# A change to a kernel

A Trainium2 kernel in raw Bass. Each change is traced through the code before it is run; then its result is given, and at the end why.

## The inputs

From the reference program:

~~~python
D_MODEL = 1024
BATCH = 1
SEQ = 512
DEPTH = 1
DEC_BATCH = 8
DEC_SEQ = 8
PAST_LEN = 256
PAGE_SIZE = 128
D_A = 512
CONV_W = 31
N_HEADS = 8
N_KV = 2
GROUP = N_HEADS // N_KV
HEAD_DIM = 64
D_ATT = N_HEADS * HEAD_DIM
N_IDX_HEADS = 4
D_IDX = 64
TOPK_MAX = 256
N_BUCKETS = 32
MAX_DIST = 128
Q_BLOCK = 128
D_C = 512
N_CGROUPS = 8
CHUNK = 128
N_EXPERTS = 16
N_GROUPS = 4
EXPERTS_PER_GROUP = N_EXPERTS // N_GROUPS
TOP_K_EXPERTS = 2
D_EXPERT = 512
ALPHA = (2 * DEPTH) ** 0.25
BETA = (8 * DEPTH) ** -0.25
LN_EPS = 1e-5
SPLIT_SIZES = [2 * D_A, D_ATT, N_KV * HEAD_DIM, N_KV * HEAD_DIM, N_IDX_HEADS * D_IDX, D_IDX, N_IDX_HEADS, 2 * D_C, 3 * D_MODEL]
SPLIT_OFFSETS = [int(o) for o in np.cumsum(SPLIT_SIZES)[:-1]]
D_IN = int(sum(SPLIT_SIZES))
kernel_name = "hybrid_conv_dsa_gmlp_moe_step"
~~~

The reference program's inputs, by name, type and shape:

~~~text
x_prompt: float32 [1, 512, 1024]
x_sample: float32 [8, 8, 1024]
cache_k: float32 [1, 20, 128, 2, 64]
cache_v: float32 [1, 20, 128, 2, 64]
cache_kidx: float32 [1, 20, 128, 64]
state_conv: float32 [1, 8, 30, 512]
page_table: int32 [8, 2]
c_prompt: float32 [1, 1024]
c_sample: float32 [8, 1024]
w_ada: float32 [1, 1024, 6144]
b_ada: float32 [1, 6144]
w_in: float32 [1, 1024, 6212]
b_in: float32 [1, 6212]
conv_k: float32 [1, 31, 512]
conv_b: float32 [1, 512]
lnA_g: float32 [1, 512]
lnA_b: float32 [1, 512]
lnC_g: float32 [1, 512]
lnC_b: float32 [1, 512]
w_s: float32 [1, 8, 128, 128]
b_s: float32 [1, 8, 128]
w_pa: float32 [1, 512, 1024]
w_pb: float32 [1, 512, 1024]
w_pc: float32 [1, 512, 1024]
w_o: float32 [1, 1024, 1024]
ln1_g: float32 [1, 1024]
ln1_b: float32 [1, 1024]
ln2_g: float32 [1, 1024]
ln2_b: float32 [1, 1024]
rel_table: float32 [32, 8]
w_router: float32 [1024, 16]
router_bias: float32 [16]
w_e_gate: float32 [1, 16, 1024, 512]
w_e_up: float32 [1, 16, 1024, 512]
w_e_down: float32 [1, 16, 512, 1024]
~~~

## The kernel

This version passes the check below. Parts that the changes do not touch are left out, as marked.

~~~python
import math
from contextlib import ExitStack
import numpy as np
import concourse.bass as bass
from concourse import mybir
F32 = mybir.dt.float32
I32 = mybir.dt.int32
ALU = mybir.AluOpType
ACT = mybir.ActivationFunctionType
AX = mybir.AxisListType
P = 128
D = 1024
KT = D // P
SEQ, NB, ST = 512, 8, 8
NS = NB * ST
NTOK = SEQ + NS
NT = 5
HALF = NTOK // 2
# ... lines 19 to 21 left out
NJ = DA // P
# ... lines 23 to 29 left out
SLEN = 640
# ... lines 31 to 56 left out
SLOT = 4096
GATED_AT = SLOT + SLOT // 2
A_CON = 0
A_RING = K_N
A_MG = A_RING + 3 * SLOT
A_HT = A_MG + 8 * NTOK
# ... lines 63 to 67 left out
EXT = 30 + SEQ + NB * (30 + ST)
# ... lines 69 to 86 left out
A_X = A_UN
# ... lines 88 to 120 left out
A_Y = A_HET + 2 * DE
A_YR = A_MG
A_HEB = A_YR + 2 * max(BLOCKS_OF) * 256
A_HETB = A_HEB + 3 * P
assert A_HETB + 2 * P <= A_MG + 4 * D
A_GA = A_RING2
# ... lines 127 to 133 stand in the diff
    small = {0: [], 1: [("st", 0), ("st", 1)], 2: [("ws", 0), ("ws", 1), ("oh", 0), ("oh", 1), ("bd",)], 3: []}
    for j in range(NJ):
        plan += [("fm", n, j, h) for n in ("ag", "a") for h in range(2)] + small[j] + ([("ck",)] if j == 0 else [])
    plan += [("fm", "q", c, h) for c in range(NC) for h in range(2)]
    plan += [("ada", 4)]
    plan += [("fm", n, j, h) for n, j in (("k", 0), ("ki", 0), ("qi", 0), ("qi", 1)) for h in range(2)]
    plan += [("ada", 5), ("cvp",), ("ada", 6), ("cvs",)]
    for t in range(NT):
        plan += [("nat", "w", t)] + ([("kv", t // 2)] if t % 2 == 0 else [])
    plan += [("nat", "v", 0), ("kv", 3), ("nat", "v", 1), ("kv", 4), ("ada", 7), ("nat", "v", 2), ("nat", "v", 3), ("nat", "v", 4), ("ada", 8)]
    plan += [("nat", "u", 0), ("nat", "u", 1), ("lnA1", 0), ("ada", 9), ("nat", "u", 2), ("lnA1", 1), ("lnA2", 0), ("nat", "u", 3), ("ada", 10)]
    plan += [("lnA1", 2), ("lnA2", 1), ("nat", "u", 4), ("mix", 0), ("ada", 11), ("lnA1", 3), ("lnA2", 2), ("mix", 1), ("lnA1", 4), ("lnA2", 3)]
    plan += [("mix", 2), ("lnA2", 4), ("yc", 0), ("mix", 3), ("yc", 1), ("yc", 2)]
# ... lines 147 to 185 left out
    return plan, sides
def full_plan():
    plan, sides = make_plan()
    n = 0
    for x in "AC":
        for f in range(KT):
            for h in range(2):
                plan += [("gate", x, f, h), ("proj", x, f, h)] + sides[n]
                n += 1
    for f in range(KT):
        for h in range(2):
            plan += [("gate", "B", f, h)] + ([("pv", "s")] if (f, h) == (0, 0) else []) + [("proj", "B", f, h)]
    for t in range(4):
        plan += [("wo", t, 0)]
        if t >= 2:
            plan += [("cum", t - 2)]
        if t >= 3:
            plan += [("near", t - 3)]
        if t:
            plan += [("h2T", t - 1, 0), ("h2T", t - 1, 1), ("rt", t - 1)]
        plan += [("wo", t, 1)]
    plan += [("wo", 4, 0), ("wo", 4, 1), ("near", 1), ("h2T", 3, 0), ("h2T", 3, 1), ("cum", 2), ("rt", 3), ("h2T", 4, 0), ("h2T", 4, 1), ("rt", 4)]
# ... lines 208 to 222 left out
class Banks:
# ... lines 224 to 226 left out
    def tile(self, key):
        return self.tiles[self.at[key] % len(self.tiles)]
# ... lines 229 to 235 left out
    def free(self, key):
        return self.free_sems[self.at[key] % len(self.tiles)]
    def taken(self, key):
        n, b = self.at[key], len(self.tiles)
        return self.free_sems[n % b], n // b + 1
# ... lines 241 to 255 left out
    mod_d = nc.dram_tensor("mod", [9, 6 * D], F32).ap()
# ... lines 257 to 260 left out
def build_in(nc, ctx, I, O, con_d, oh_d, row_d, tab_d, mod_d, h2_d, y_d):
    arena = ctx.enter_context(nc.sbuf_tensor("arena", [P, A_END], F32))
    ints = ctx.enter_context(nc.sbuf_tensor("ints", [P, 96], I32))
# ... lines 264 to 280 left out
    HT = V(A_HT, KT, 640)
# ... lines 282 to 299 left out
    X = V(A_X, NT, D)
# ... lines 301 to 309 left out
    a_rows = V(A_RING + SLOT, KT, 1024)
# ... lines 311 to 338 left out
    I_PG, I_SA, I_SB, I_L, I_NOV, I_E, I_ORD = 0, 16, 21, 26, 52, 54, 64
# ... lines 340 to 344 left out
    plan = full_plan()
# ... lines 346 to 359 left out
    tt = Banks(banks[3:5], keys_of("T"), sem("t_full"), [sem(f"t_free{b}") for b in range(2)])
# ... lines 361 to 374 left out
    def quarter_tiles(bank):
        return bank.rearrange("p (k n) -> p k n", n=P)
# ... lines 377 to 390 left out
    def ev(name):
        if name not in named:
            named[name] = sem(name)
        return named[name]
# ... lines 395 to 400 left out
    rows_of = lambda t: P if t < 4 else NS
# ... lines 402 to 410 left out
    def load_weights(sp, n):
        key = loads[n]
# ... lines 413 to 433 left out
        elif key[0] in "uv":
            a = C_U if key[0] == "u" else C_VV
            sp.dma_start(kn, w_in_cols(a, a + 512)).then_inc(inc, 16)
        elif key[0] == "g":
            a = C_G + "ABC".index(key[1]) * D + 512 * key[2]
            sp.dma_start(kn, w_in_cols(a, a + 512)).then_inc(inc, 16)
            w, cols = I["w_p" + key[1].lower()][0], slice(512 * key[2], 512 * key[2] + 512)
            kf = proj_half(key)
            if key[1] == "B":
                for n2 in range(NKV):
                    sp.dma_start(kf[n2 * HD:n2 * HD + HD], w[n2 * 256:n2 * 256 + 256, cols].rearrange("(c d) f -> d c f", d=HD)).then_inc(inc, 16)
            else:
                sp.dma_start(kf, w[:, cols].rearrange("(k p) n -> p k n", p=P)).then_inc(inc, 16)
        else:
            sp.dma_start(kn, I["w_o"][0][:, 512 * key[1]:512 * key[1] + 512].rearrange("(k p) n -> p k n", p=P)).then_inc(inc, 16)
    def load_bias(act, i, c):
        t = tab_d.tensor
        if i != "s":
            k = P * (i + 1)
            for n in range(NKV):
                src = bass.AP(t, (4 * n + c) * P * SLEN + P - 1 + 384 - P * i, [[SLEN - 1, P], [1, k]])
                act.dma_start(BM[:, n, 0:k], src).then_inc(ev("bias_in"), 16)
# ... lines 456 to 467 left out
    for k in plan:
# ... lines 469 to 478 left out
    last_use[("adp", 0)] = pos[("adp", 0)]
    released.sort(key=lambda k: last_use[k])
# ... lines 481 to 490 left out
    sp_order.sort(key=lambda x: x[0])
    def expert_weights(sp, e, z):
# ... lines 493 to 496 left out
        sp.dma_start(ring[z].rearrange("p (k n) -> p k n", k=k), w.rearrange(rows, p=P)).then_inc(ev(f"w_in{z}"), 16)
    @block.sync
    def _(sp):
        sp.dma_start(CN[0:1, :], I["c_prompt"]).then_inc(ev("c_in"), 16)
        sp.dma_start(CN[1:9, :], I["c_sample"]).then_inc(ev("c_in"), 16)
        sp.dma_start(con, con_d[:, 0:K_N]).then_inc(ev("consts"), 16)
        def first_conditioning(g):
# ... lines 504 to 518 stand in the diff
            sp.wait_ge(ev("yb_up"), 17)
            def mod_rows(cols):
                return (mod_d[0:1, cols:cols + D].partition_broadcast(P),
                        bass.AP(mod_d.tensor, 6 * D + cols, [[6 * D, NB], [0, ST], [1, D]]))
            for name, cols in (("g1", 2 * D), ("sc", 4 * D), ("sh", 3 * D)):
                whole, samples = mod_rows(cols)
                sp.dma_start(BC[name + "p"], whole).then_inc(ev("rows_in"), 16)
# ... lines 526 to 530 left out
        for _, what, n in sp_order:
            if what == "ring":
                if n < 2:
                    continue
                if n == 3:
                    sp.wait_ge(ev("table_rows"), 16)
                    sp.dma_start(tab_d, row_d.unsqueeze(1).broadcast_to([8, P, SLEN])).then_inc(ev("table_out"), 16)
# ... lines 538 to 541 left out
            elif what == "pages":
                if n == 0:
                    sp.wait_ge(ev("yct_up"), NT)
                    sp.wait_ge(ev("vchunk_out"), 16)
                    sp.wait_ge(ev("page_ids"), 16)
                with sp.Fori(4 * n, 4 * n + 4) as g:
                    page = sp.value_load(ints[0:1, bass.ds(g, 1)], min_val=0, max_val=NPOOL - 1)
                    sp.dma_start(arena[:, bass.ds(g * P + A_KP, P)].rearrange("p (z d) -> p z d", z=2),
                                 I["cache_kidx"][0, bass.ds(page, 1)].rearrange("a s d -> (a s) d").unsqueeze(1).broadcast_to([P, 2, HD])).then_inc(ev("pages_in"), 16)
# ... lines 551 to 554 left out
            else:
                if n == 0:
                    sp.wait_ge(*tt.full(("kit", 3)))
                with sp.Fori(4 * n, 4 * n + 4) as g:
                    page = sp.value_load(ints[0:1, bass.ds(g, 1)], min_val=0, max_val=NPOOL - 1)
# ... lines 560 to 565 left out
        for t in range(NT):
            if t >= 2:
                sp.wait_ge(ev("x_added"), 2 * t - 2)
            src = I["x_prompt"][0, t * P:t * P + P, :] if t < 4 else I["x_sample"].rearrange("b t f -> (b t) f")
            sp.dma_start(XR[0:rows_of(t), t % 2, :], src).then_inc(ev(f"xr_in{t % 2}"), 16)
# ... lines 571 to 577 left out
        sp.dma_start(h2_d[SEQ:NTOK, :], H2[0:NS, 0, :]).then_inc(ev("h2_out0"), 16)
# ... lines 579 to 582 left out
        for i in range(2, NE):
            e = sp.value_load(ints[0:1, I_ORD + TURNS[i]:I_ORD + TURNS[i] + 1], min_val=0, max_val=NE - 1)
# ... lines 585 to 618 left out
    def _(pool):
# ... lines 620 to 633 left out
        for key in plan:
            kind = key[0]
            if kind == "ada":
                n = key[1]
                if n == 8:
                    own.link(pool.memset(ZERO, 0.0))
                    pool.dma_start(y_d[FAR_ROWS:SLOTS].rearrange("(p n) (h d) -> p (n h) d", p=P, d=512),
                                   ZERO.unsqueeze(1).broadcast_to([P, NOV * TS * 2 // P, 512])).then_inc(ev("far_zeroed"), 16)
                    pool.dma_start(y_d[NBLK * BLK:FAR_ROWS].rearrange("p (h d) -> p h d", d=512),
                                   ZERO[0:FAR_ROWS - NBLK * BLK].unsqueeze(1).broadcast_to([FAR_ROWS - NBLK * BLK, 2, 512])).then_inc(ev("far_zeroed"), 16)
                if n == 4:
                    pool.wait_ge(*tt.full(("adp", 3)))
# ... lines 646 to 657 left out
            elif kind == "nat":
                _, what, t = key
                if what == "w" and t == 0:
                    pool.wait_ge(ev("biasb"), 80)
                pool.wait_ge(*mm.taken(key))
# ... lines 663 to 684 left out
            elif kind == "proj":
                _, x, f, h = key
                n = pair_no[(x, f, h)]
                z, cols = n % 2, slice(h * HALF, h * HALF + HALF)
                pool.wait_ge(*mm.taken(("gate", x, f, h)))
# ... lines 690 to 692 left out
                pool.wait_ge(*mm.taken(key))
                if x == "A":
                    pool.tensor_tensor(MG[:, f, cols], GT[:, z, :], PJ[:, z, :], ALU.mult).then_inc(ev("merged"), 1)
                else:
                    own.link(pool.tensor_tensor(PJ[:, z, :], GT[:, z, :], PJ[:, z, :], ALU.mult))
                    pool.tensor_tensor(MG[:, f, cols], MG[:, f, cols], PJ[:, z, :], ALU.add).then_inc(ev("merged"), 1)
# ... lines 699 to 719 left out
        for g in range(TILES):
# ... lines 721 to 724 left out
            pool.indirect_dma_start(G[:, g % 2, :], None, h2_d, bass.IndirectOffsetOnAxis(ints[:, I_L + g:I_L + g + 1], 0)).then_inc(ev(f"rows_gathered{g % 2}"), 16)
        pool.wait_ge(ev("further_known"), 1)
        nov = pool.value_load(ints[0:1, I_NOV:I_NOV + 1], min_val=0, max_val=NOV)
        for s in range(NOV):
            with pool.If(nov > s):
                pool.wait_ge(ev("gt_full"), TILES + s - 1)
                z, c = far_buf(s % 2), I_L + TILES + s
                pool.indirect_dma_start(G[:, z, :], None, h2_d, bass.IndirectOffsetOnAxis(ints[:, c:c + 1], 0)).then_inc(ev(f"rows_gathered{z}"), 16)
# ... lines 733 to 739 left out
        for t in range(NT):
            n = rows_of(t)
            pool.indirect_dma_start(GAT[0:n, t, :], None, y_d,
                                    bass.IndirectOffsetOnAxis(ints[0:n, I_SA + t:I_SA + t + 1], 0)).then_inc(ev(f"first_in{t}"), 16)
        pool.wait_ge(ev("yo_out1"), 64 * (NE // 2))
        for t in range(NT):
            n = rows_of(t)
            pool.wait_ge(ev(f"first_in{t}"), 16)
            pool.indirect_dma_start(GAT[0:n, t, :], None, y_d, bass.IndirectOffsetOnAxis(ints[0:n, I_SB + t:I_SB + t + 1], 0),
# ... lines 749 to 755 left out
    def _(act):
# ... lines 757 to 762 left out
        for n in range(NKV):
            act.dma_start(PRN[R_Q:R_Q + 4, n * HD:n * HD + HD],
                          b_in[C_Q + n * 256:C_Q + n * 256 + 256].rearrange("(c d) -> c d", d=HD)).then_inc(ev("small_in"), 16)
            act.dma_start(PRN[R_KI:R_KI + 1, n * HD:n * HD + HD], b_in[C_KI:C_KI + HD].unsqueeze(0)).then_inc(ev("small_in"), 16)
# ... lines 767 to 781 left out
        for key in plan:
            kind = key[0]
            if kind == "oh":
# ... lines 785 to 787 left out
                act.activation(TAB[0:8, a:b], at.tile(key)[0:8, 0:b - a], ACT.Copy).then_inc(at.free(key), 1)
                if h == 1:
                    act.wait_ge(*at.taken(("oh", 0)))
                    act.wait_ge(*at.taken(("oh", 1)))
                    act.dma_start(row_d, TAB[0:8, :]).then_inc(ev("table_rows"), 16)
            elif kind == "ada":
# ... lines 794 to 797 left out
                for g in range(4):
                    last = act.activation(mod_buf(n)[:, g * P:g * P + P], mm.tile(key)[32 * g:32 * g + 9, 0:P], ACT.Copy)
                    own.done(last) if g < 3 else last.then_inc(mm.free(key), 1)
                own.need()
                act.wait_ge(*mm.taken(key))
                act.sem_inc(ev("mod_raw"), 1)
            elif kind == "adp":
                g = key[1]
                act.wait_ge(*tt.full(key))
# ... lines 807 to 821 stand in the diff
                act.wait_ge(*tt.full(("xTs",)))
                act.dma_start(WSN, I["w_s"][0].rearrange("g t s -> t g s")).then_inc(ev("ws_in"), 16)
                for h in range(2):
                    act.dma_start(STN[0:120, h, :], I["state_conv"][0, 4 * h:4 * h + 4].rearrange("b r f -> (b r) f")).then_inc(ev("state_in"), 16)
                act.dma_start(REL[0:NBUCK, :], I["rel_table"]).then_inc(ev("table_parts"), 16)
                act.dma_start(OH[0:NBUCK, :], oh_d).then_inc(ev("table_parts"), 16)
            elif kind == "fm" and key[1] != "a":
                _, name, j, h = key
                cols = slice(h * HALF, h * HALF + HALF)
                rg = early_in(key)
                act.wait_ge(*rg.full(key))
                src = rg.tile(key)[:, 0:HALF]
                if name == "ag":
# ... lines 835 to 839 left out
                    act.activation(LP[:, n % 2, 0:HALF], src, ACT.Tanh, bias=PARH[:, R_A + 4 + j:R_A + 5 + j], scale=0.5).then_inc(rg.free(key), 1)
                else:
                    dst, r = {"q": (QT[:, j], R_Q + j), "k": (KTT, R_K), "ki": (KIT, R_KI), "qi": (QIT[:, j % 2], R_QI + j)}[name]
                    act.activation(dst[:, cols], src, ACT.Identity, bias=PAR[:, r:r + 1]).then_inc(mm.free(key), 1)
            elif kind == "kv":
# ... lines 845 to 850 left out
                act.activation(ko, tt.tile(key)[0:n, 0:192], ACT.Copy).then_inc(tt.free(key), 1)
                act.wait_ge(*tt.taken(key))
# ... lines 853 to 860 left out
            elif kind in ("cvp", "cvs"):
                n, dst = (CW - 1, PTT[0:CW - 1, 0, :]) if kind == "cvp" else (NS, PTT[0:NS, 1, :])
                act.wait_ge(*tt.full(key))
                act.activation(dst, tt.tile(key)[0:n, :], ACT.Copy).then_inc(tt.free(key), 1)
                act.wait_ge(*tt.taken(key))
# ... lines 866 to 872 left out
            elif kind == "nat":
                _, what, t = key
                act.wait_ge(*mm.full(key))
                src = mm.tile(key)
                if what == "w":
                    own.done(act.activation(VA[:, t, :], src[:, 0:P], ACT.Copy))
                    own.need()
                    act.activation(WI[:, 4 * t:4 * t + 4], src[:, P:NW], ACT.Copy).then_inc(mm.free(key), 1)
                else:
                    dst = UN if what == "u" else VN
                    if t < 4:
                        act.activation(dst[:, t, :], src, ACT.Copy).then_inc(mm.free(key), 1)
                    else:
                        own.done(act.activation(dst[0:NS, t, 0:256], src[0:NS, 0:256], ACT.Copy))
                        own.need()
                        act.activation(dst[0:NS, t, 256:512], src[NS:P, 0:256], ACT.Copy).then_inc(mm.free(key), 1)
# ... lines 889 to 898 left out
            elif kind == "gate":
                _, x, f, h = key
# ... lines 901 to 906 left out
            elif kind == "proj":
                _, x, f, h = key
                n = pair_no[(x, f, h)]
                act.wait_ge(*mm.full(key))
                act.activation(PJ[:, n % 2, :], mm.tile(key)[:, 0:HALF], ACT.Copy).then_inc(mm.free(key), 1)
# ... lines 912 to 916 left out
            elif kind == "h2T":
                _, t, h = key
# ... lines 919 to 922 left out
                src = tt.tile(key).rearrange("p (k n) -> p k n", n=P)
                act.activation(H2T[:, 4 * h:4 * h + 4, 0:n], src[:, :, 0:n], ACT.Copy).then_inc(tt.free(key), 1)
# ... lines 925 to 932 left out
        def rows_up(g, z):
            act.wait_ge(ev("gt_full"), g + 1)
            act.activation(HG[:, z, 0:4, :], quarter_tiles(banks[3]), ACT.Copy).then_inc(ev("gt_a"), 1)
        rows_up(0, 0)
        act.activation(HG[:, 0, 4:8, :], quarter_tiles(banks[4]), ACT.Copy).then_inc(ev("gt_b"), 1)
        for b in range(NBLK + 2):
# ... lines 939 to 945 left out
            if d >= 0:
# ... lines 947 to 952 left out
                act.activation(YR[:, i % 2, d - FIRST[i], :], banks[6 + d % 2][:, 0:256], ACT.Copy, scale=WBLK[:, d:d + 1]).then_inc(ev("yo_up"), 1)
# ... lines 954 to 958 left out
        nov = act.value_load(ints[0:1, I_NOV:I_NOV + 1], min_val=0, max_val=NOV)
        def further(s, i, p):
# ... lines 961 to 967 left out
            own.done(act.activation(YO[:, p, 0:512], banks[6], ACT.Copy, scale=w))
            act.activation(YO[:, p, 512:D], banks[7], ACT.Copy, scale=w).then_inc(ev("yo_up"), 1)
# ... lines 970 to 977 left out
    def _(dve):
# ... lines 979 to 982 left out
        def stats(src, n):
            link(dve.bn_stats(STAT[0:n, 0:6], src))
# ... lines 985 to 991 left out
        def conv():
            acc_s = [ACC[:, j, SEQ:NTOK].rearrange("p (b t) -> p b t", t=ST) for j in range(NJ)]
            def old_s(j, w):
                v = AES[:, j, 30 + SEQ:EXT].rearrange("p (b x) -> p b x", x=30 + ST)
                return v[:, :, w:w + ST] if type(w) is int else v[:, :, bass.ds(w, ST)]
            conv_n = ev("conv_steps")
            for j in range(NJ):
                ts(ACC[:, j, 0:SEQ], AES[:, j, 0:SEQ], CK[:, j, 0:1], PAR[:, R_CB + j:R_CB + j + 1], ALU.mult, ALU.add).then_inc(conv_n, 1)
            for j in range(NJ):
                ts(acc_s[j], old_s(j, 0), CK[:, j, 0:1], PAR[:, R_CB + j:R_CB + j + 1], ALU.mult, ALU.add).then_inc(conv_n, 1)
            with dve.Fori(1, CW) as w:
                for j in range(NJ):
                    dve.wait_ge(conv_n, w * 8 + (j - 7))
                    stt(ACC[:, j, 0:SEQ], arena[:, bass.ds(w + (A_AE + j * EXT), SEQ)], arena[:, bass.ds(w + (A_CK + j * CW), 1)],
                        ACC[:, j, 0:SEQ], ALU.mult, ALU.add).then_inc(conv_n, 1)
                for j in range(NJ):
                    dve.wait_ge(conv_n, w * 8 + (j - 3))
                    stt(acc_s[j], old_s(j, w), arena[:, bass.ds(w + (A_CK + j * CW), 1)], acc_s[j], ALU.mult, ALU.add).then_inc(conv_n, 1)
            dve.wait_ge(conv_n, 8 * CW)
# ... lines 1011 to 1017 stand in the diff
            link(tt_(new, new, per_sample(KT), ALU.mult))
            link(tt_(new, new, per_sample(0), ALU.add))
            dve.sem_inc(ev("ht_dve"), 1)
            if g == 3:
                dve.tensor_copy(HT[:, :, NTOK:NTOK + NS], HT[:, :, SEQ:NTOK]).then_inc(ev("ht_twice"), 1)
        def top_rounds(i, a, b):
# ... lines 1024 to 1040 left out
        def route(t):
            n = rows_of(t)
            dve.wait_ge(*at.taken(("rt", t)))
# ... lines 1044 to 1051 left out
            link(dve.tensor_reduce(GBUF[0:n, t, 0:4], sums, AX.X, ALU.max))
# ... lines 1053 to 1056 left out
            link(tt_(SBUF_[0:n, t, 0:NE].rearrange("p (g e) -> p g e", e=4), q, group_out.unsqueeze(2).broadcast_to([n, 4, 4]), ALU.add))
# ... lines 1058 to 1064 left out
        def near_rows(t, ps):
# ... lines 1066 to 1074 left out
            tt_(HOT[0:n, t % 2], AT01[0:n].unsqueeze(2).broadcast_to([n, 2, TS]), RCON[0:n, R_LO:].unsqueeze(1).broadcast_to([n, 2, TS]),
                ALU.is_equal).then_inc(ev("near_hot"), 1)
        def place_tokens(ps):
            dve.wait_ge(*at.full(("cnt",)))
            link(dve.tensor_copy(CNT, ps[:, 0:NE]))
            table = lambda k: con[:, k:k + NE].unsqueeze(1).broadcast_to([P, NE, NE])
            per_expert = lambda v: v.unsqueeze(2).broadcast_to([P, NE, NE])
            to_all = lambda v: v.unsqueeze(1).broadcast_to([P, NT, NE])
            link(stt(KEY, CNT, float(NE), con[:, K_KEY:K_KEY + NE], ALU.mult, ALU.add))
            link(tt_(CMP, KEY.unsqueeze(1).broadcast_to([P, NE, NE]), per_expert(KEY), ALU.is_gt))
            link(dve.tensor_reduce(NUM, CMP, AX.X, ALU.add))
            link(tt_(CMP, per_expert(NUM), table(K_NUM), ALU.is_equal))
            link(tt_(CMP2, CMP.rearrange("p e r -> p r e"), table(K_NUM), ALU.mult))
            link(dve.tensor_reduce(ORD, CMP2, AX.X, ALU.add))
            link(dve.tensor_copy(ints[:, I_ORD:I_ORD + NE], ORD))
# ... lines 1090 to 1123 left out
        def weigh_rows():
            link(tt_(GATE, TH, MSK, ALU.mult))
            link(dve.tensor_reduce(SUM5, GATE, AX.X, ALU.add))
            link(dve.reciprocal(SUM5, SUM5))
            link(tt_(GATE, GATE, SUM5.unsqueeze(2).broadcast_to([P, NT, NE]), ALU.mult))
            for s_, w_ in ((SA, WGA), (SB_, WGB)):
                link(tt_(EQ, SLM, s_.unsqueeze(2).broadcast_to([P, NT, NE]), ALU.is_equal))
                link(tt_(EQ, EQ, GATE, ALU.mult))
                link(dve.tensor_reduce(w_, EQ, AX.X, ALU.add))
            link(tt_(OHW, GE[:, :, 0:NHI], GE[:, :, 1:NHI + 1], ALU.subtract))
            tt_(OHW, OHW, WGAB.unsqueeze(2).broadcast_to([P, 2 * NT, NHI]), ALU.mult).then_inc(ev("rows_weighted"), 1)
        def further_tiles():
            link(tt_(TEXP, BEFORE, OVER, ALU.add))
            done(dve.tensor_copy(ints[:, I_NOV:I_NOV + 1], TEXP[:, NE - 1:NE]))
            sel = CMP[:, 0:NOV, :]
            link(tt_(sel, TEXP.unsqueeze(1).broadcast_to([P, NOV, NE]),
                     con[:, K_STEP:K_STEP + NOV].unsqueeze(2).broadcast_to([P, NOV, NE]), ALU.is_le))
            link(dve.tensor_reduce(CNT[:, 0:NOV], sel, AX.X, ALU.add))
            link(ts(CNT[:, 0:NOV], CNT[:, 0:NOV], NE - 1.0, None, ALU.min))
            link(dve.tensor_copy(ints[:, I_E:I_E + NOV], CNT[:, 0:NOV]))
            dve.sem_inc(ev("further_known"), 1)
        for key in plan:
# ... lines 1146 to 1151 left out
            if kind == "mod":
# ... lines 1153 to 1155 left out
            mine = kind in ("par", "ck", "ws", "st", "cT", "mT", "xTs", "bd", "lnA1", "mix", "yc", "dots", "kit", "kts", "wo", "cum", "near")
# ... lines 1157 to 1159 left out
            if kind == "par":
# ... lines 1161 to 1168 left out
            elif kind == "ws":
# ... lines 1170 to 1172 left out
                tt_(WS[:, 4 * h:4 * h + 4, :], quarter_tiles(ps), tri.unsqueeze(1).broadcast_to([P, 4, P]), ALU.mult).then_inc(tt.free(key), 1)
# ... lines 1174 to 1178 left out
            elif kind == "st":
                h = key[1]
                ext = AES[:, :, 30 + SEQ:EXT].rearrange("p j (b x) -> p j b x", x=30 + ST)
                src = ps[:, 0:4 * 120].rearrange("p (j b r) -> p j b r", j=NJ, b=4)
                for j in range(NJ):
                    last = dve.tensor_copy(ext[:, j, 4 * h:4 * h + 4, 0:30], src[:, j])
                    last.then_inc(tt.free(key), 1) if j == NJ - 1 else link(last)
            elif kind == "cT":
                done(dve.tensor_copy(CT, ps[:, 0:KT * 9].rearrange("p (k n) -> p k n", n=9)))
                link(dve.memset(CTP, 0.0))
                dve.tensor_copy(CTP[:, :, 0:9], ps[:, 0:KT * 9].rearrange("p (k n) -> p k n", n=9)).then_inc(tt.free(key), 1)
            elif kind == "mT":
                g = key[1]
                two = slice(2 * g, 2 * g + 2)
                tt_(MT.rearrange("p (z f) n -> p z f n", z=2)[:, :, two, :], ps[:, 0:P].rearrange("p (z f n) -> p z f n", z=2, f=2)[:, :, :, 0:9],
# ... lines 1194 to 1202 stand in the diff
            elif kind == "fm" and key[1] == "a":
                _, _, j, h = key
                n = glu_no[(j, h)]
                rg, gates = early_in(key), early_in(("fm", "ag", j, h))
                dve.wait_ge(*gates.taken(("fm", "ag", j, h)))
                gate = LP[:, n % 2, 0:HALF]
# ... lines 1209 to 1216 left out
                else:
                    m = SEQ - HALF
                    done(stt(AES[:, j, 30 + HALF:30 + SEQ], ps[:, 0:m], bias, gate[:, 0:m], ALU.add, ALU.mult))
                    ext = AES[:, j, 30 + SEQ:EXT].rearrange("p (b x) -> p b x", x=30 + ST)
# ... lines 1221 to 1224 left out
                if n == 2 * NJ - 1:
                    ext = AES[:, :, 30 + SEQ:EXT].rearrange("p j (b x) -> p j b x", x=30 + ST)
# ... lines 1227 to 1247 left out
            elif kind == "mix":
                t = key[1]
                n = rows_of(t)
                bs = (PAR[:, R_BS:R_BS + NCG] if t < 4 else BS2)[0:n].unsqueeze(2).broadcast_to([n, NCG, HD])
# ... lines 1252 to 1255 left out
                dve.wait_ge(*at.taken(key))
                dve.wait_ge(ev("u_biased"), t + 1)
                tt_(UN[0:n, t, :], TMP[0:n], UN[0:n, t, :], ALU.mult).then_inc(ev("sgu_up"), 1)
            elif kind == "yc":
# ... lines 1260 to 1264 left out
                dve.tensor_copy(YT["C"][:, :, t * P:t * P + n], quarter_tiles(ps)[:, :, 0:n]).then_inc(tt.free(key), 1)
                dve.wait_ge(*tt.taken(key))
                dve.sem_inc(ev("yct_up"), 1)
            elif kind == "dots":
                _, i, h = key
# ... lines 1270 to 1276 left out
                if h == 0:
                    ts(SC[:, 0:k], ps[:, 0:k], 0.0, w, ALU.max, ALU.mult).then_inc(at.free(key), 1)
                    dve.wait_ge(*at.taken(key))
                else:
                    ts(TMP[:, 0:k], ps[:, 0:k], 0.0, w, ALU.max, ALU.mult).then_inc(at.free(key), 1)
                    dve.wait_ge(*at.taken(key))
# ... lines 1283 to 1295 left out
            elif kind == "lg":
                _, i, c = key
# ... lines 1298 to 1325 left out
            elif kind == "pt":
                _, i, c = key
# ... lines 1328 to 1343 left out
            elif kind == "pv":
# ... lines 1345 to 1352 left out
                else:
# ... lines 1354 to 1356 left out
                    dve.tensor_copy(YT["B"][HD:P, :, SEQ:NTOK], heads[HD:P, :, 1, :]).then_inc(at.free(key), 1)
                dve.wait_ge(*at.taken(key))
# ... lines 1359 to 1361 left out
            elif kind == "wo":
                _, t, h = key
                n = rows_of(t)
                r, x = R[0:n, t % 2, :], XR[0:n, t % 2, :]
                cols = slice(512 * h, 512 * h + 512)
# ... lines 1367 to 1378 left out
                if t < 4:
                    tt_(r[:, cols], ps, BC["g1p"][:, cols], ALU.mult).then_inc(mm.free(key), 1)
# ... lines 1381 to 1385 left out
                dve.wait_ge(*mm.taken(key))
                stt(r[:, cols], x[:, cols], ALPHA, r[:, cols], ALU.mult, ALU.add).then_inc(ev("x_added"), 1)
# ... lines 1388 to 1426 left out
        def rows_up(g, z):
            dve.wait_ge(ev("gt_full"), g + 1)
            dve.tensor_copy(HG[:, z, 4:8, :], quarter_tiles(banks[4])).then_inc(ev("gt_b"), 1)
# ... lines 1430 to 1461 left out
        nov = dve.value_load(ints[0:1, I_NOV:I_NOV + 1], min_val=0, max_val=NOV)
        def further(s, i, p):
# ... lines 1464 to 1467 left out
            dve.tensor_copy(HET[:, p, :, :], quarter_tiles(banks[5])).then_inc(ev("het_up"), 1)
# ... lines 1469 to 1486 left out
    def _(pe):
# ... lines 1488 to 1491 left out
        def flip(out, src):
            return pe.transpose(out, src, ident[0:src.shape[0], 0:src.shape[0]])
# ... lines 1494 to 1496 left out
        def carry(key, k):
            _, name, j, h = key
            a = (512 if name == "ag" else 0) + j * P
            return pe.matmul(early_in(key).tile(key)[:, 0:HALF], a_rows[:, k, a:a + P], HT[:, k, h * HALF:h * HALF + HALF], start=k == 0, stop=k == KT - 1)
        def mix_out(key, ks):
            _, t, h = key
# ... lines 1503 to 1515 left out
            for k in ks:
                if t < 4:
                    last = pe.matmul(ps, MG[:, k, t * P:t * P + P], w[k], start=k == 0, stop=k == KT - 1)
                else:
                    for z in range(2):
                        last = pe.matmul(ps[NS * z:NS * z + NS, 0:256], MG[:, k, SEQ:NTOK], w[k][:, 256 * z:256 * z + 256], start=k == 0, stop=k == KT - 1)
            return last
        pe.wait_ge(ev("consts"), 16)
        for key in plan:
            kind = key[0]
            if kind == "tk":
                continue
            if kind == "mod":
                continue
            if kind == "acc":
                _, f, i0, i1 = key
# ... lines 1532 to 1538 stand in the diff
            ring_of = {"M": mm, "T": tt, "A": at}[ring_name(key)]
            split = kind in ("lg", "pt") and key[1] != "s"
            if kind == "rt" and key[1] < 3:
                mix_out(("wo", key[1] + 1, 1), range(0, 4))
            if not split and kind != "wo":
                if ring_of.old(key):
                    pe.wait_ge(*ring_of.room(key))
                ps = ring_of.tile(key)
            if kind == "par":
                pe.wait_ge(ev("small_in"), 16 * 13)
                last = flip(ps[:, 0:NR + 16], PRN[0:NR + 16, :])
            elif kind == "ck":
                pe.wait_ge(ev("convk_in"), 16)
                for j in range(NJ):
                    last = flip(ps[:, j * CW:j * CW + CW], CKN[0:CW, j * P:j * P + P])
            elif kind == "ws":
                pe.wait_ge(ev("ws_in"), 16)
                for g in range(4):
                    last = flip(ps[:, g * P:g * P + P], WSN[:, 4 * key[1] + g, :])
            elif kind == "bd":
                pe.wait_ge(*tt.taken(("ws", 0)))
                pe.wait_ge(*tt.taken(("ws", 1)))
# ... lines 1561 to 1565 left out
            elif kind == "st":
                pe.wait_ge(ev("state_in"), 32)
                for j in range(NJ):
                    last = flip(ps[:, j * 120:j * 120 + 120], STN[0:120, key[1], j * P:j * P + P])
# ... lines 1570 to 1573 left out
            elif kind == "cT":
                pe.wait_ge(ev("c_silu"), 1)
                for k in range(KT):
                    last = flip(ps[:, k * 9:k * 9 + 9], CN[0:9, k * P:k * P + P])
# ... lines 1578 to 1583 left out
            elif kind == "adp":
                g = key[1]
                if g == 0:
                    pe.wait_ge(*tt.taken(("cT",)))
                pe.wait_ge(ev(f"adp_in{g}"), 32)
                for k in range(KT):
                    for q in range(4):
                        last = pe.matmul(ps[32 * q:32 * q + 32, 0:P], CTP[:, k, :], adp_buf[g][:, k, q * P:q * P + P], start=k == 0, stop=k == KT - 1)
            elif kind == "mT":
# ... lines 1593 to 1604 stand in the diff
                _, name, j, h = key
                if key in EARLY:
                    if key == EARLY[0]:
# ... lines 1608 to 1613 stand in the diff
                    lk, a = {"q": (("q",), j * P), "k": (("k",), 0), "ki": (("k",), P), "qi": (("k",), 2 * P + j * P)}[name]
                    got(lk)
                    w = slot8(lk)
                    last = group(ps[:, 0:HALF], [(w[:, k, a:a + P], HT[:, k, h * HALF:h * HALF + HALF]) for k in range(KT)])
            elif kind == "kv":
                t = key[1]
                n = rows_of(t)
                for x in range(2):
                    pe.wait_ge(*mm.taken(("fm", "k", 0, x)))
                    pe.wait_ge(*mm.taken(("fm", "ki", 0, x)))
                flip(ps[0:n, 0:P], KTT[:, t * P:t * P + n])
                last = flip(ps[0:n, P:192], KIT[0:HD, t * P:t * P + n])
            elif kind == "cvp":
                pe.wait_ge(ev("glu_up"), 2 * NJ)
                for j in range(NJ):
                    last = flip(ps[0:CW - 1, j * P:j * P + P], AES[:, j, SEQ:SEQ + CW - 1])
            elif kind == "cvs":
                pe.wait_ge(ev("cvs_staged"), 1)
                for j in range(NJ):
                    last = flip(ps[0:NS, j * P:j * P + P], CVS[:, j, :])
            elif kind == "nat":
                _, what, t = key
                if what == "w":
                    pe.wait_ge(ev("w132_in"), 32)
                    pe.wait_ge(ev("ht_twice"), 1)
                    last = group(ps[:, 0:NW], [(HT[:, k, t * P:t * P + P], W1[:, k, :]) for k in range(KT)])
                else:
                    got((what,))
                    w = slot8((what,))
                    if t < 4:
                        last = group(ps, [(HT[:, k, t * P:t * P + P], w[:, k, :]) for k in range(KT)])
                    else:
                        for k in range(KT):
                            for z in range(2):
                                last = pe.matmul(ps[NS * z:NS * z + NS, 0:256], HT[:, k, SEQ:NTOK], w[:, k, 256 * z:256 * z + 256], start=k == 0, stop=k == KT - 1)
            elif kind == "lnA1":
                t = key[1]
                pe.wait_ge(ev("conv_done"), 1)
                for j in range(NJ):
                    last = flip(ps[0:rows_of(t), j * P:j * P + P], ACC[:, j, t * P:t * P + rows_of(t)])
            elif kind == "lnA2":
                t = key[1]
                n = rows_of(t)
                pe.wait_ge(*tt.taken(("lnA1", t)))
                for j in range(NJ):
                    last = flip(ps[:, j * P:j * P + n], LP[0:n, t % 2, j * P:j * P + P])
# ... lines 1660 to 1666 left out
            elif kind == "yc":
# ... lines 1668 to 1670 left out
                for j in range(NJ):
                    last = flip(ps[:, j * P:j * P + n], UN[0:n, t, j * P:j * P + P])
            elif kind == "dots":
                _, i, h = key
                r = slice((h % 2) * HD, (h % 2) * HD + HD)
                if (i, h) == (1, 0):
                    for x in range(2):
                        for j in range(2):
                            pe.wait_ge(*mm.taken(("fm", "qi", j, x)))
                if i != "s":
                    last = pe.matmul(ps[:, 0:P * (i + 1)], QIT[r, h // 2, i * P:i * P + P], KIT[r, 0:P * (i + 1)], start=True, stop=True)
                else:
                    if h == 0:
                        pe.wait_ge(ev("qim_ready"), 2)
                        pe.wait_ge(*tt.taken(("kit", 2)))
                        pe.wait_ge(*tt.taken(("kit", 3)))
# ... lines 1687 to 1699 left out
            elif kind == "lg":
                _, i, c = key
                if i != "s":
                    if (i, c) == (0, 0):
                        for x in range(2):
                            for c2 in range(NC):
                                pe.wait_ge(*mm.taken(("fm", "q", c2, x)))
# ... lines 1707 to 1713 left out
                else:
                    pe.wait_ge(ev("qm_ready"), c + 1)
                    if c == 0:
                        pe.wait_ge(*tt.taken(("kts", 2)))
                        pe.wait_ge(*tt.taken(("kts", 3)))
# ... lines 1719 to 1726 left out
            elif kind == "pt":
                _, i, c = key
# ... lines 1729 to 1743 left out
            elif kind == "pv":
                i, c = (key[1:] + (0,))[0:2]
                if i != "s":
                    for n in range(NKV):
                        pe.wait_ge(*tt.taken(("pt", i, c, n)))
# ... lines 1749 to 1753 left out
                else:
                    for c2 in range(NC):
                        pe.wait_ge(*tt.taken(("pt", "s", c2)))
# ... lines 1757 to 1762 left out
            elif kind == "gate":
                _, x, f, h = key
# ... lines 1765 to 1769 left out
            elif kind == "proj":
                _, x, f, h = key
                lk = ("g", x, f // 4)
                got(lk)
                if (f, h) == (0, 0):
                    if x == "A":
                        for t in (3, 4):
                            pe.wait_ge(*tt.taken(("lnA2", t)))
# ... lines 1778 to 1785 left out
            elif kind == "h2T":
                _, t, h = key
# ... lines 1788 to 1791 left out
            elif kind == "rt":
# ... lines 1793 to 1795 left out
                for h in range(2):
                    pe.wait_ge(*tt.taken(("h2T", t, h)))
# ... lines 1798 to 1843 left out
        def hidden(b):
# ... lines 1845 to 1848 left out
            if b == FIRST[i]:
                pe.wait_ge(ev(f"w_in{3 * (i % 2)}"), 16 * (i // 2 + 1))
                pe.wait_ge(ev(f"w_in{3 * (i % 2) + 1}"), 16 * (i // 2 + 1))
# ... lines 1852 to 1863 left out
        def down(b):
            i = turn_of[b]
            if b == FIRST[i]:
                pe.wait_ge(ev(f"w_in{3 * (i % 2) + 2}"), 16 * (i // 2 + 1))
# ... lines 1868 to 1896 left out
        def further(s, i, p):
# ... lines 1898 to 1903 left out
            pe.wait_ge(ev(f"w_in{3 * p}"), 16 * i + 16 * (NE // 2 + 1))
            group(banks[0], [(HG[:, z, k, :], wg[:, k, :]) for k in range(KT)])
            pe.wait_ge(ev(f"w_in{3 * p + 1}"), 16 * i + 16 * (NE // 2 + 1))
# ... lines 1907 to 1914 left out
            pe.wait_ge(ev(f"w_in{3 * p + 2}"), 16 * i + 16 * (NE // 2 + 1))
# ... lines 1916 to 1957 left out
def kernel(**inputs):
# ... lines 1959 to 1961 left out
    arrays, I, O = {}, {}, {}
    for name in INPUTS:
# ... lines 1964 to 1967 left out
        I[name] = nc.dram_tensor("in_" + name, a.shape, mybir.dt.from_np(a.dtype), kind="ExternalInput").ap()
    for name, a in (("constants", constants()), ("buckets", buckets())):
        arrays[name] = a
        I[name] = nc.dram_tensor(name, a.shape, F32, kind="ExternalInput").ap()
# ... lines 1972 to 1976 left out
~~~

## The check

Each version is built for the chip and then run in the instruction-level simulator with its race detector on. The run must end, and the outputs must be finite and agree with the reference within bounds. A version can fail by a data race, a semaphore race, a deadlock, NaN or inf, wrong values, a read of memory that it has not written, or a refusal by the build. The simulator fills memory that was never written with NaN and refuses most reads of bytes that still belong to an earlier tile.

## Change 1, to the kernel above

~~~diff
--- before.py
+++ after.py
@@ -127,7 +127,7 @@
 A_BC2 = A_XR
 A_O = A_H2
 def make_plan():
-    plan = [("cT",), ("adp", 0), ("par",), ("mT", 0)] + [("xT", f) for f in range(KT)] + [("xTs",), ("mod", 0)]
+    plan = [("cT",)] + [("xT", t, z) for t in range(4) for z in range(2)] + [("xTs",), ("par",), ("adp", 0), ("mT", 0), ("mod", 0)]
     for g in range(3):
         plan += [("acc", 2 * g, 0, 6), ("adp", g + 1), ("acc", 2 * g + 1, 0, 3), ("mT", g + 1), ("mod", g + 1), ("acc", 2 * g + 1, 3, 6)]
     plan += [("acc", 6, 0, 6)]
@@ -504,15 +504,18 @@
             for z in range(2):
                 a = D * z + 256 * g
                 sp.dma_start(adp_buf[g][:, :, 256 * z:256 * z + 256], I["w_ada"][0][:, a:a + 256].rearrange("(k p) n -> p k n", p=P)).then_inc(ev(f"adp_in{g}"), 16)
-        first_conditioning(0)
-        sp.dma_start(ints[0:1, I_PG:I_PG + 16], I["page_table"].rearrange("b g -> (b g)").unsqueeze(0)).then_inc(ev("page_ids"), 16)
         for t in range(NT):
             src = I["x_prompt"][0, t * P:t * P + P, :] if t < 4 else I["x_sample"].rearrange("b t f -> (b t) f")
-            sp.dma_start(X[0:rows_of(t), t, :], src).then_inc(ev("x_in"), 16)
+            sp.dma_start(X[0:rows_of(t), t, :], src).then_inc(ev(f"x_in{t % 2}"), 16)
+        sp.dma_start(ints[0:1, I_PG:I_PG + 16], I["page_table"].rearrange("b g -> (b g)").unsqueeze(0)).then_inc(ev("page_ids"), 16)
+        def a_columns(k, n, cols, name):
+            sp.dma_start(a_rows[:, k:k + n, cols], I["w_in"][0][P * k:P * k + P * n, cols].rearrange("(k p) n -> p k n", p=P)).then_inc(ev(name), 16)
         for g in range(4):
-            if g:
-                first_conditioning(g)
-            sp.dma_start(a_rows[:, 2 * g:2 * g + 2, :], I["w_in"][0][256 * g:256 * g + 256, 0:1024].rearrange("(k p) n -> p k n", p=P)).then_inc(ev(f"a_in{g}"), 16)
+            first_conditioning(g)
+            a_columns(2 * g, 2, slice(0, P), f"a_in{g}")
+            a_columns(2 * g, 2, slice(512, 512 + 2 * P), f"a_in{g}")
+        a_columns(0, KT, slice(P, 512), "a_rest")
+        a_columns(0, KT, slice(512 + 2 * P, 1024), "a_rest")
         def load_rows():
             sp.wait_ge(ev("mod_out0"), 16 * 4)
             sp.wait_ge(ev("mod_out1"), 16 * 4)
@@ -807,15 +810,16 @@
                 if g >= 2:
                     act.wait_ge(*tt.full(("mT", g - 2)))
                 act.activation(MB[:, g % 2, :], tt.tile(key)[:, 0:P], ACT.Copy).then_inc(tt.free(key), 1)
-            elif kind == "xT" and key[1] % 2 == 0:
-                f = key[1]
+            elif kind == "xT" and key[2] == 0:
+                t = key[1]
                 act.wait_ge(*tt.full(key))
-                act.activation(HT[:, f, 0:SEQ], tt.tile(key), ACT.Copy).then_inc(tt.free(key), 1)
+                act.activation(HT[:, 0:4, t * P:t * P + P], quarter_tiles(tt.tile(key)), ACT.Copy).then_inc(tt.free(key), 1)
             elif kind == "mod":
                 g = key[1]
                 f = 2 * g + 1
                 act.wait_ge(ev("modT_up"), g + 1)
-                act.wait_ge(*tt.taken(("xT", f)))
+                for t in range(4):
+                    act.wait_ge(*tt.taken(("xT", t, f // 4)))
                 act.activation(HT[:, f, 0:SEQ], HT[:, f, 0:SEQ], ACT.Identity, bias=MT[:, f, 0:1], scale=MT[:, 8 + f, 0:1]).then_inc(ev("ht_act"), 1)
                 if g < 3:
                     continue
@@ -1011,7 +1015,8 @@
             dve.nop().then_inc(ev("conv_done"), 1)
         def modulate(g):
             f, two = 2 * g, slice(2 * g, 2 * g + 2)
-            dve.wait_ge(*tt.taken(("xT", f)))
+            for t in range(4):
+                dve.wait_ge(*tt.taken(("xT", t, f // 4)))
             done(ts(HT[:, f, 0:SEQ], HT[:, f, 0:SEQ], MT[:, 8 + f, 0:1], MT[:, f, 0:1], ALU.mult, ALU.add))
             new = HT[:, two, SEQ:NTOK].rearrange("p f (b t) -> p f b t", t=ST)
             per_sample = lambda z: MT[:, z + 2 * g:z + 2 * g + 2, 1:9].unsqueeze(3).broadcast_to([P, 2, NB, ST])
@@ -1194,9 +1199,10 @@
                     BT[:, :, two].unsqueeze(3).broadcast_to([P, 2, 2, 9]), ALU.add).then_inc(tt.free(key), 1)
                 dve.wait_ge(*tt.taken(key))
                 dve.sem_inc(ev("modT_up"), 1)
-            elif kind == "xT" and key[1] % 2 == 1:
+            elif kind == "xT" and key[2] == 1:
+                t = key[1]
                 dve.wait_ge(*tt.full(key))
-                dve.tensor_copy(HT[:, key[1], 0:SEQ], tt.tile(key)).then_inc(tt.free(key), 1)
+                dve.tensor_copy(HT[:, 4:8, t * P:t * P + P], quarter_tiles(tt.tile(key))).then_inc(tt.free(key), 1)
             elif kind == "xTs":
                 link(dve.tensor_copy(HT[:, :, SEQ:NTOK], ps.rearrange("p (f n) -> p f n", f=KT)))
                 dve.sem_inc(tt.free(key), 1)
@@ -1532,7 +1538,7 @@
                 pe.wait_ge(ev("ht_dve"), f // 2 + 1)
                 if f % 2:
                     pe.wait_ge(ev("ht_act"), f // 2 + 1)
-                pe.wait_ge(ev(f"a_in{f // 2}"), 16)
+                pe.wait_ge(ev(f"a_in{f // 2}"), 32)
                 for k2 in EARLY[i0:i1]:
                     carry(k2, f)
                 continue
@@ -1593,12 +1599,12 @@
                 pe.wait_ge(*tt.taken(("adp", key[1])))
                 last = flip(ps[:, 0:P], MB[:, key[1] % 2, :])
             elif kind == "xT":
-                f = key[1]
-                if f == 0:
-                    pe.wait_ge(ev("x_in"), 16 * NT)
-                for t in range(4):
-                    last = flip(ps[:, t * P:t * P + P], X[:, t, f * P:f * P + P])
+                _, t, z = key
+                pe.wait_ge(ev(f"x_in{t % 2}"), 16 * (t // 2 + 1))
+                for f in range(4):
+                    last = flip(ps[:, f * P:f * P + P], X[:, t, (4 * z + f) * P:(4 * z + f + 1) * P])
             elif kind == "xTs":
+                pe.wait_ge(ev("x_in0"), 16 * 3)
                 for f in range(KT):
                     last = flip(ps[:, f * NS:f * NS + NS], X[0:NS, 4, f * P:f * P + P])
             elif kind == "fm":
@@ -1608,6 +1614,7 @@
                         pe.wait_ge(ev("ht_act"), 4)
                     last = carry(key, KT - 1)
                 elif name in ("a", "ag"):
+                    pe.wait_ge(ev("a_rest"), 32)
                     for k in range(KT):
                         last = carry(key, k)
                 else:
~~~

### Trace

1. The hunks in order.
 - `make_plan`: eight `("xT", t, z)` keys replace `("xT", f)`. `par`, `adp 0` and `mT 0` now come after `xTs`. This touches the order on the T ring (`tt`, banks 3 and 4).
 - SP stream: the X loads now come before conditioning and count on `x_in0`/`x_in1` by `t % 2` instead of one `x_in`. `a_rows` loads are split by columns, with semaphores `a_in{g}` (two DMAs each) and `a_rest` (two DMAs).
 - ACT `xT`: evacuates z=0 into `HT[:, 0:4, t*P:t*P+P]`. `mod` waits on four keys.
 - DVE `modulate`: waits on four keys. DVE `xT`: evacuates z=1 into `HT[:, 4:8, ...]`.
 - PE `acc`: waits for 32 on `a_in`.
 - PE `xT`: waits `x_in{t % 2}` at `16 * (t // 2 + 1)`. PE `xTs`: waits `x_in0` at 48.
 - PE `fm` a/ag: waits `a_rest` at 32.

2. T ring. `Banks` uses `self.at[key] % len(self.tiles)` with two tiles. If T keys count in plan order: cT=0, xT(0,0)=1, xT(0,1)=2, and so on up to xT(3,1)=8, xTs=9, par=10, adp0=11, mT0=12. All z=0 keys land on one bank, freed by ACT, and all z=1 keys on the other, freed by DVE. Can PE overwrite a bank before its evacuation? The non-split path does `pe.wait_ge(*ring_of.room(key))` whenever the key has an older tenant, so this closes. ACT, DVE and PE all walk one plan, and the moved keys keep their own waits. `adp 0` still needs `cT`, which is earlier. No cycle appears: each xT needs the constants, its X load, which SP issues with no wait ahead of it, and at most a bank freed by an earlier key.

3. Evacuation shapes. PE for xT(t,z) writes four 128x128 transposes at `ps[:, f*P:f*P+P]`, taken from `X[:, t, (4*z+f)*P:...]`. For t=0, z=0 the columns are 0 to 511; for t=3, z=1 they are 512 to 1023. `quarter_tiles` views the 512-column bank as [P, 4, 128]. The destinations `HT[:, 0:4, t*P:t*P+P]` and `HT[:, 4:8, t*P:t*P+P]` have the same shape [P, 4, 128]. Feature tile 4z+f lands at HT row 4z+f, so the values match the old layout. ScalarE and VectorE may both read PSUM and write SBUF, and the two banks are distinct. The transposes fill a whole bank without accumulation, so nothing is lost there.

4. Does `mod` read HT before all four token blocks are there? For g=0, f=0 and 1 give f//4 = 0. For g=1, f=2 and 3 give 0. For g=2, f=4 and 5 give 1. For g=3, f=6 and 7 give 1. Each waits for t=0..3 of the right half, so all 512 columns are written. The sample columns come from `xTs` on DVE through `link(...)`, before the DVE arithmetic on them. ACT modulates only `0:SEQ`. This closes.

5. `a_rows` coverage. `a_columns(2g, 2, 0:128)` and `(2g, 2, 512:768)` load a for j=0 and ag for j=0 and 1. `carry` uses `a = (512 if name == "ag" else 0) + j*P`. The plan order of a/ag keys is ag0 (two halves), a0 (two), ag1 (two). If `EARLY` is the first six, as `acc` ranges 0 to 6 suggest, its columns are exactly 512:640, 0:128 and 640:768, all covered. The definition of `EARLY` is left out. The last carry, k=7, for an EARLY key follows `acc 6`, whose wait on `a_in3` at 32 covers k=6 and 7. The remaining columns 128:512 and 768:1024 come on `a_rest`, and the full total 32 is awaited before any other a/ag group. `a_in{g}` at 32 is likewise the full total of its two DMAs, so partial counts from either cannot satisfy it. These semaphores close.

6. X semaphores. SP issues, with no wait between them: t=0 on `x_in0`, t=1 on `x_in1`, t=2 on `x_in0`, t=3 on `x_in1`, t=4 on `x_in0`. The totals are 48 and 32. PE's waits are:
 - xT(0,z): `x_in0` >= 16
 - xT(1,z): `x_in1` >= 16
 - xT(2,z): `x_in0` >= 32
 - xT(3,z): `x_in1` >= 32
 - xTs: `x_in0` >= 48

 Does `x_in0` >= 16 mean that block 0 has landed? Only if t=2 and t=4 cannot add to the count first.

7. Nothing holds them back. The loop body is just `sp.dma_start(X[0:rows_of(t), t, :], src).then_inc(ev(f"x_in{t % 2}"), 16)`. The Trainium skill's DMA page says that a DMA's increment comes as separate completions from up to 16 engines, that completion is not FIFO per issuing engine, and that with two DMAs in flight on one semaphore a wait for the first can pass on the second's early completions. It asks for one semaphore per in-flight slot. For example, 10 engine completions from t=0 and 6 from t=2 give 16, and PE would transpose `X[:, 0, ...]` with rows still missing.

8. Could an ordering elsewhere save it? Contrast the later XR loop in the same SP stream: it also alternates `xr_in{t % 2}`, but carries `if t >= 2: sp.wait_ge(ev("x_added"), 2 * t - 2)`, so its next DMA on a parity is issued only after the earlier block has been used. The new X loop has no such wait. Issue on the same SP queue does not help by the page cited. The old code waited only for `16 * NT`, the full total, which no mixture can meet early. So `x_in0` at 16 and 32, and `x_in1` at 16, are each met by different sets of increments. Only 48 on `x_in0` and 32 on `x_in1` are sound totals.

9. The same gap also leaves PE's read of `X[:, 0, ...]` unordered with its DMA write, since the wait does not prove that the write ended. That is a consequence of the ambiguous wait rather than a separate missing wait.

10. Remaining places. The `page_ids` load writes `ints`, keeps its own semaphore, and moves only in order. ACT's loads into `WSN` and `STN` still wait on `tt.full(("xTs",))`, after every PE read of X. The operands of `a_columns` are plain DRAM to SBUF copies with a contiguous last dim; they are legal. Other readers of the old name `x_in` may stand in omitted lines, but the printed PE wait was converted.

11. Weighing. Layout, ring and `a_rows` changes hold on the printed lines. The one fault is the parity semaphore on five DMAs issued back to back and waited at intermediate counts. The program has it on every schedule, and the first such wait is reached at the first `xT` key, near the start. A detector that checks which increments can satisfy a wait should report it there as a semaphore race, ahead of any wrong data. The remaining chance of a pass is that the simulator treats one queue's completions as ordered.

Verdict before the run: it fails with a semaphore race (chance of passing: 10 in 100).

### Result

The version failed with a semaphore race.

~~~text
SemaphoreRace: PE (I-4996) waits for semaphore $122 x_in0 >= 16, which can be met by SP (I-55) (incremented it to 16) and also by SP (I-59) (incremented it to 48): on hardware the wait may pass after either.
~~~

## Trying a fix

Steps 6 to 8 found this fault. The message's `x_in0` >= 16 is PE's wait for block 0; the loads come in `t` order, so I-55 (to 16) is likely `t` = 0 and I-59 (to 48) `t` = 4. Each in-flight block needs its own count; `a_in{g}` and `a_rest` already wait for totals.

~~~diff
--- before.py
+++ after.py
@@ -507,5 +507,5 @@
         for t in range(NT):
             src = I["x_prompt"][0, t * P:t * P + P, :] if t < 4 else I["x_sample"].rearrange("b t f -> (b t) f")
-            sp.dma_start(X[0:rows_of(t), t, :], src).then_inc(ev(f"x_in{t % 2}"), 16)
+            sp.dma_start(X[0:rows_of(t), t, :], src).then_inc(ev(f"x_in{t}"), 16)
         sp.dma_start(ints[0:1, I_PG:I_PG + 16], I["page_table"].rearrange("b g -> (b g)").unsqueeze(0)).then_inc(ev("page_ids"), 16)
         def a_columns(k, n, cols, name):
@@ -1601,9 +1601,9 @@
             elif kind == "xT":
                 _, t, z = key
-                pe.wait_ge(ev(f"x_in{t % 2}"), 16 * (t // 2 + 1))
+                pe.wait_ge(ev(f"x_in{t}"), 16)
                 for f in range(4):
                     last = flip(ps[:, f * P:f * P + P], X[:, t, (4 * z + f) * P:(4 * z + f + 1) * P])
             elif kind == "xTs":
-                pe.wait_ge(ev("x_in0"), 16 * 3)
+                pe.wait_ge(ev("x_in4"), 16)
                 for f in range(KT):
                     last = flip(ps[:, f * NS:f * NS + NS], X[0:NS, 4, f * P:f * P + P])
~~~

Each of `x_in0` to `x_in4` now receives exactly one increment of 16, so PE's wait at 16 can be met only by the block that it reads, and the early loads still overlap. Three more semaphores are taken from the 256 on the core, of which some are reserved; the printed number $122 suggests room, though left-out lines take others. A second fault, in the reordered T ring or in the split `a_rows` loads, may have been hidden, but the printed waits there cover their producers. Chance of passing: 87 in 100.

The patched version passed the check.

The run confirms that one semaphore per X block closes the race, and that nothing behind it fails in the simulator; the patched version was not run on a chip. The patch cures the fault and adds no order among the loads: all five stay unheld and each block is still awaited alone. It gives up three more semaphores. The three edited places, in two hunks, were tested only together.

## Why change 1 failed

The rule is from the Trainium skill's DMA page: completion is not FIFO per issuing engine, and DMAs in flight that share a semaphore can fill each other's count, so only the full total proves that all have landed. Before the change, one semaphore was awaited only at `16 * NT`, a total that no subset reaches. With the waits of change 1, a chip could transpose an X block that has not fully landed; this was not run on a chip.

The trace in hindsight. The forecast before the run was right. Steps 6 to 8 decided it: unheld loads on a shared semaphore, awaited at intermediate counts, and the contrast with the XR loop, which waits on `x_added`. Step 5 guessed that `EARLY` is the first six a/ag keys, its definition being left out; step 2 assumed ring positions by plan order; step 10 left other readers of `x_in` open. The patched version keeps every other line of the change, so in the simulator the split `a_rows` loads and the reordered ring hold. The failed run also closes the doubt in step 11 about whether one queue's completions count as ordered for this wait: the checker does not order the increments of I-55 and I-59 on `x_in0`.

To carry over. When one full-total DMA wait is split into per-block waits, check that each block in flight has its own semaphore, or that a wait holds back the next DMA on a shared one until the earlier block has landed or the wait for it has passed.
